# A change to a kernel

A Trainium2 kernel in Tile. Each change is traced through the code before it is run; then its result is given, and at the end why.

## The inputs

From the reference program:

~~~python
D_MODEL = 1024
BATCH = 1
SEQ = 1024
DEPTH = 2
DEC_BATCH = 8
DEC_SEQ = 8
PAST_LEN = 1024
PAGE_SIZE = 128
N_META = 16
CONV_WIDTH = 4
CHUNK = 64
BLOCK = 128
FRONT_PAD = BLOCK - N_META
DN_HEADS = 4
DN_DK = 128
DN_DV = 128
DN_QK = DN_HEADS * DN_DK
DN_V = DN_HEADS * DN_DV
DN_CONV = 2 * DN_QK + DN_V
SSM_HEADS = 4
SSM_HEADDIM = 64
SSM_GROUPS = 2
SSM_STATE = 128
SSM_INNER = SSM_HEADS * SSM_HEADDIM
SSM_BC = SSM_GROUPS * SSM_STATE
SSM_CONV = SSM_INNER + 2 * SSM_BC
SWA_Q_HEADS = 4
SWA_KV_HEADS = 2
SWA_HEAD_DIM = 64
SWA_Q = SWA_Q_HEADS * SWA_HEAD_DIM
SWA_KV = SWA_KV_HEADS * SWA_HEAD_DIM
WINDOW = 128
ROPE_THETA = 10000.0
D_MIX = DN_V + SSM_INNER + SWA_Q
D_FF = -(-8 * D_MODEL // (3 * 256)) * 256
IN_WIDTHS = (DN_CONV, DN_V, DN_HEADS, DN_HEADS, SSM_CONV, SSM_INNER, SSM_HEADS, SWA_Q, SWA_KV, SWA_KV)
D_IN = sum(IN_WIDTHS)
kernel_name = "hymba_style_deltanet_ssd_swa_decoder_step"
~~~

The reference program's inputs, by name, type and shape:

~~~text
x_prompt: float32 [1, 1024, 1024]
x_sample: float32 [8, 8, 1024]
state_dn: float32 [2, 8, 4, 128, 128]
state_dn_conv: float32 [2, 8, 3, 1536]
state_ssm: float32 [2, 8, 4, 64, 128]
state_ssm_conv: float32 [2, 8, 3, 768]
cache_swa_k: float32 [2, 8, 128, 2, 64]
cache_swa_v: float32 [2, 8, 128, 2, 64]
meta_tokens: float32 [16, 1024]
w_in: float32 [2, 1024, 3596]
dn_conv_w: float32 [2, 4, 1536]
dn_a_log: float32 [2, 4]
dn_dt_bias: float32 [2, 4]
dn_norm_w: float32 [2, 128]
ssm_conv_w: float32 [2, 4, 768]
ssm_conv_b: float32 [2, 768]
ssm_a_log: float32 [2, 4]
ssm_dt_bias: float32 [2, 4]
ssm_d: float32 [2, 4]
ssm_norm_w: float32 [2, 256]
swa_sinks: float32 [2, 4]
w_out: float32 [2, 1024, 1024]
g_pre_mix: float32 [2, 1024]
g_post_mix: float32 [2, 1024]
g_pre_ffn: float32 [2, 1024]
g_post_ffn: float32 [2, 1024]
w_ffn_in: float32 [2, 1024, 5632]
w_ffn_out: float32 [2, 2816, 1024]
~~~

## The kernel

This version passes the check below. Parts that the changes do not touch are left out, as marked.

~~~python
from contextlib import ExitStack
import numpy as np
import concourse.bass as bass
import concourse.tile as tile
from concourse import mybir
F32 = mybir.dt.float32
F16 = mybir.dt.float16
I32 = mybir.dt.int32
AF = mybir.ActivationFunctionType
ALU = mybir.AluOpType
AX = mybir.AxisListType
PSUM = bass.MemoryType.PSUM
DRAM = bass.MemoryType.DRAM
DEPTH = 2
NT = 9
NTOK = 1104
D = 1024
NF = 22
WS = 128.0
XS = 4.0
DS = 1.0 / (WS * XS)
GROUPS = ((0, 384), (384, 384), (768, 336))
RW = 1131
HT = NTOK // 2
CH = ((0, 256), (256, 296))
HB = ((0, 512), (1696, 1184))
HS = 0.5 * DS * DS * XS
NPL = 3
NPT = 3
EPS = 1e-6
def tsz(i):
    return 128 if i < 8 else 80
def const_arrays():
# ... lines 34 to 66 left out
    pos = np.concatenate([ar(1024), 1024 + np.tile(ar(8), 8), 1024 + ar(16), np.zeros(48, int)]).astype(f)
# ... lines 68 to 71 left out
    sn = np.concatenate([-sn, sn], 1).reshape(9, 128, 64).transpose(1, 0, 2).reshape(128, 576)
    csa = {"cs": cs, "swam": swam, "swt": swt}
    csb = {"sn": sn, "sws": sws.reshape(128, 384), "kva": kva}
    h = np.float16
    c16 = {"ident": np.eye(128, dtype=h)}
    for s in range(7):
        m = np.eye(128, dtype=h)
        i, jj = j[:, None], j[None, :]
        m = m - ((i >> (s + 1) == jj >> (s + 1)) & ((i >> s) & 1 == 1) & ((jj >> s) & 1 == 0)).astype(h)
        c16[f"m{s}"] = m
        if s == 0:
            c16["m0t"] = np.ascontiguousarray(m.T)
    def pack(d):
        off, o = {}, 0
        for n, a in d.items():
            off[n] = (o, a.shape[1])
            o += a.shape[1]
        return np.ascontiguousarray(np.concatenate(list(d.values()), 1)), off
    return pack(c32), pack(csa), pack(csb), pack(c16)
(C32, O32), (CSA, OSA), (CSB, OSB), (C16, O16) = const_arrays()
OSW = {n: (k,) + v for k, o in enumerate((OSA, OSB)) for n, v in o.items()}
IN_TILES = [c + h * 128 for h in range(4) for c in (0, 512, 1024, 1536)] + [2056 + t * 128 for t in range(6)]
NG = 23
NOW = -1.0
class Plan:
    HOP = {"T": 200.0, "V": 150.0, "S": 170.0, "G": 140.0, "D": 900.0}
    RATE = {"V": (1.04, 90.0), "S": (0.85, 55.0), "G": (2.1, 60.0)}
    def __init__(self):
        self.clk = dict.fromkeys("TVSGD", 0.0)
        self.wr = {}
        self.done = {}
        self.banks, self.start, self.acc = {}, {}, {}
        self.tasks = []
        self.last = 0.0
    @staticmethod
    def box(a):
        row, pn = a.ap[0]
        lo = a.offset % row if row else a.offset
        p0 = a.offset // row if row else 0
        hi = lo + 1 + sum((n - 1) * s for s, n in list(a.ap)[1:])
        b = 2 if a.dtype == F16 else 4
        return p0, p0 + pn, lo * b, hi * b
    def bank(self, tag):
        return min(self.acc.get(t, 0.0) for t in self.banks[tag]) if tag in self.banks else 0.0
    def take(self, tag, n, tile):
        b = self.banks.setdefault(tag, [""] * n)
        k = min(range(n), key=lambda k: self.acc.get(b[k], 0.0))
        name = tile.tensor.name
        self.start[name] = self.acc.get(b[k], 0.0)
        b[k] = name
        self.acc[name] = self.start[name]
    def note(self, k, name, out, ins, acc):
        t = max(self.clk[k], self.start.pop(out.tensor.name, 0.0))
        for a in ins:
            if a.space == DRAM:
                continue
            p0, p1, lo, hi = self.box(a)
            for q0, q1, l, h, w in self.wr.get(a.tensor.name, ()):
                if q0 < p1 and p0 < q1 and l < hi and lo < h:
                    t = max(t, w)
        n = 1
        for s in out.shape[1:]:
            n *= s
        if k == "T":
            if name == "transpose":
                n = ins[0].shape[0]
                c = n * (0.42 if ins[0].dtype == F16 else 0.84)
            else:
                c = n * (0.42 if ins[0].dtype == F16 else 1.68)
            e = t + c + 3
            self.clk[k] = e
        elif k == "D":
            b = out.shape[0] * n * 4
            self.clk[k] = t + 60 + b / 200.0
            e = t + 1500 + b / 200.0
        else:
            if name == "tensor_reduce":
                n = 1
                for s in ins[0].shape[1:]:
                    n *= s
            r, f = self.RATE[k]
            e = t + r * n + f
            if k == "S" and ins[0].dtype == F32 and ins[0].space != PSUM:
                e += 60
            if acc:
                e += 65
            self.clk[k] = e
        for a in [out] + ins:
            if a.tensor.name in self.acc:
                self.acc[a.tensor.name] = max(self.acc[a.tensor.name], e + self.HOP[k])
        if k != "D" or out.space != DRAM:
            for o in [out] + acc:
                if o.space == DRAM:
                    continue
                b = self.box(o)
                L = self.wr.setdefault(o.tensor.name, [])
                L[:] = [x for x in L if not (b[0] <= x[0] and x[1] <= b[1] and b[2] <= x[2] and x[3] <= b[3])]
                L.append(b + (e + self.HOP[k],))
            self.last = max(self.last, e + self.HOP[k])
    def engine(self, eng, k):
        plan = self
        class E:
            def __getattr__(self, name):
                f = getattr(eng, name)
                def call(*a, **kw):
                    r = f(*a, **kw)
                    aps = [x for x in list(a) + [v for n, v in kw.items() if n not in ("out", "accum_out")]
                           if isinstance(x, bass.AP)]
                    out = kw.get("out")
                    if out is None:
                        out, aps = aps[0], aps[1:]
                    plan.note(k, name, out, aps, [kw["accum_out"]] if "accum_out" in kw else [])
                    return r
                return call
        return E()
    def mark(self, *keys):
        for key in keys:
            self.done[key] = self.last
    def add(self, prio, gen):
        self.tasks.append([prio, 0.0, None, gen])
        self.tasks.sort(key=lambda x: x[0])
    def run(self, *until):
        done = self.done
        while not until or any(k not in done for k in until):
            now = self.clk["T"]
            best = None
            for x in self.tasks:
                w = x[2]
                ready = x[1]
                if type(w) is str:
                    ready = max(ready, self.bank(w))
                elif w is not None:
                    if callable(w):
                        if not w():
                            continue
                    else:
                        if any(k not in done for k in w):
                            continue
                        ready = x[1] = max([x[1]] + [done[k] for k in w])
                    x[2] = None
                if ready <= now + 30:
                    best = x
                    break
                if best is None or ready < first:
                    best, first = x, ready
            if best is None:
                if not until:
                    return
                raise RuntimeError("nothing can go on before " + str(until))
            self.last = now
            try:
                r = next(best[3])
            except StopIteration:
                self.tasks.remove(best)
                continue
            best[1], best[2] = self.last, None
            if r == NOW:
                best[1] = 0.0
            elif type(r) is str:
                best[1], best[2] = 0.0, r
            elif type(r) is float:
                best[1] = max(self.last, r)
            elif r is not None:
                best[2] = r
def build(tc, A, depth=DEPTH):
    nc = tc.nc
    P = Plan()
    V, S, G, T, DQ = (P.engine(e, k) for e, k in ((nc.vector, "V"), (nc.scalar, "S"), (nc.gpsimd, "G"),
                                                 (nc.tensor, "T"), (nc.sync, "D")))
    dma = DQ.dma_start
    mark, done = P.mark, P.done
    es = ExitStack()
    def pool(name, bufs=1, space=None, stack=es, **k):
        if space is not None:
            k["space"] = space
        if stack is not es:
            k["reuse_waits"] = "tile"
        return stack.enter_context(tc.tile_pool(name=name, bufs=bufs, **k))
    def act(out, in_, func=AF.Copy, **k):
        S.activation(out=out, in_=in_, func=func, **k)
    def stt(out, a, s, b, op0, op1):
        V.scalar_tensor_tensor(out, a, s, b, op0=op0, op1=op1)
    def tt(out, a, b, op):
        n = 1
        for x in out.shape[1:]:
            n *= x
        t = {k: max(P.clk[k], P.clk["T"]) + P.RATE[k][0] * n for k in "VG"}
        (V if t["V"] <= t["G"] else G).tensor_tensor(out, a, b, op=op)
    def vts(out, a, s1, s2=None, op0=ALU.mult, op1=None):
        if op1 is None:
            V.tensor_scalar(out, a, s1, s2, op0=op0)
        else:
            V.tensor_scalar(out, a, s1, s2, op0=op0, op1=op1)
    MUL, ADD, SUB, MAX = ALU.mult, ALU.add, ALU.subtract, ALU.max
    cpool = pool("const")
    lpool = pool("layer", 2)
    rawp = pool("raw", 2)
    wp = pool("w", 3)
    xnp = pool("xn")
    sm = pool("small", 2)
    abp = pool("ab", 2)
    bigp = pool("big", NG)
    psd = pool("psd", 2, PSUM)
    psm = pool("psm", 1, PSUM)
    drp = pool("dram", 1, DRAM)
    c32 = cpool.tile(list(C32.shape), F32, name="c32")
    c16 = cpool.tile(list(C16.shape), F16, name="c16")
    def K32(n):
        o, w = O32[n]
        return c32[:, o:o + w]
    def K16(n):
        o, w = O16[n]
        return c16[:, o:o + w]
    ident, U, U8, ONES, OB8, SEGM = (K32(n) for n in ("ident", "u", "u8", "ones", "ob8", "segm"))
    id16 = K16("ident")
    zd = drp.tile([depth, NTOK, 256], F32, name="zd")
    od = drp.tile([depth, NT, 128, D], F32, name="od")
    md = drp.tile([depth, NT, 128, 768], F32, name="md")
    xd = [drp.tile([NTOK, D], F32, name=f"xd{i}") for i in range(2 * depth)]
    def PS(tag):
        n = {"tr": 1, "inv": 2, "ch": 1, "o": 2}[tag]
        t = psm.tile([128, 512], F32, tag=tag, bufs=n, name="ps_" + tag)
        P.take(tag, n, t)
        return t
    def v4(p):
        return p.rearrange("p (a c) -> p a c", a=4)
    alt = [0]
    def pd(wide=False):
        if wide:
            alt[0] += 1
            k = alt[0] // 2 % 3
            if k:
                return PS("o" if k == 1 else "inv")
        return psd.tile([128, 512], F32, tag="d", name="pd")
    live = [0]
    def room(n):
        return lambda: live[0] + n <= NG
    def hold(n=1):
        live[0] += n
        assert live[0] <= NG, live[0]
    def free(n=1):
        live[0] -= n
    def big(shape, dt, name):
        return bigp.tile(shape, dt, tag="g", name=name)
    def later(key, fn, n=0):
        def g():
            yield (key,)
            fn()
            free(n)
            mark((key, "st"))
        P.add(0, g())
    wfree = {"w": 3, "w2": 0, "f": 0, "raw": 2}
    w2p = [None]
    slab = {}
    queue = []
    def want(key, src, n, where):
        queue.append((key, src, n, where))
    took, split = [0], [0]
    seven = [False]
    def load7(my, key, src):
        r = []
        seven[0] = True
        for z in range(2):
            yield lambda: wfree["raw"] > 0
            wfree["raw"] -= 1
            r.append(rawp.tile([128, 1024], F32, tag="raw", name="raw"))
            dma(r[z], src[z])
        seven[0] = False
        (a, b), (c, d) = ((t[:, :512], t[:, 512:]) for t in r)
        yield None
        for k in range(4):
# ... lines 343 to 345 left out
            w = (w2p[0] if where == "w2" else wp).tile([128, 2, 1024], F16, tag=where, name="wsp")
            def put(o, x):
                yield P.clk["V"]
                act(w[:, o, :512], x, scale=WS)
                stt(w[:, o, 512:], x, WS, w[:, o, :512], MUL, SUB)
# ... lines 351 to 371 left out
    def loader():
        while True:
# ... lines 374 to 381 left out
                continue
            wfree["raw"] -= 1
            raw = rawp.tile([128, 1024], F32, tag="raw", name="raw")[:, :n]
            dma(raw, src)
            yield None
            def avail():
                if split[0] != my:
                    return False
                if where == "f":
                    return ("ffn", key[1]) in done and wfree["w2"] + wfree["w"] + wfree["f"] > 0
                if where == "w":
                    return wfree["w"] > 0
                return live[0] < NG and (where == "g" or where in done)
            yield avail
            yield P.clk["V"]
            if where == "f":
                where = "w2" if wfree["w2"] else "w" if wfree["w"] else "f"
            elif where != "w":
                where = "g"
            if where == "g":
                hold()
            else:
                wfree[where] -= 1
            split[0] += 1
            pl, tag = {"g": (bigp, "g"), "f": (bigp, "g"), "w": (wp, "w"), "w2": (w2p[0], "w2")}[where]
            w = pl.tile([128, 2, n], F16, tag=tag, name="wsp")
            act(w[:, 0, :n], raw, scale=WS)
            stt(w[:, 1, :n], raw, WS, w[:, 0, :n], MUL, SUB)
            wfree["raw"] += 1
            slab[key] = (w, where)
            mark(key)
            yield NOW
    def drop(key):
        w, where = slab.pop(key)
        if where == "g":
            free()
        else:
            wfree[where] += 1
    def first_load(s):
        key = ("wA", 0, s)
        hold(2)
        raw = big([128, 1024], F32, "raw")
        dma(raw, A["wtA"][0, s].rearrange("p a b -> p (a b)"))
        yield None
        w = big([128, 2, 1024], F16, "wsp")
        act(w[:, 0], raw, scale=WS)
        stt(w[:, 1], raw, WS, w[:, 0], MUL, SUB)
        slab[key] = (w, "g")
        yield None
        free()
        mark(key)
    def rsqrt(x, C, n, mul, add, tag):
        a = sm.tile([128, n], F32, tag="rq_a" + tag, name="rqa")[:C]
        y = sm.tile([128, n], F32, tag="rq_y" + tag, name="rqy")[:C]
        t = sm.tile([128, n], F32, tag="rq_t" + tag, name="rqt")[:C]
        vts(a, x, mul, add, MUL, ADD)
        yi = y.bitcast(I32)
        vts(yi, a.bitcast(I32), 1, None, ALU.logical_shift_right)
        vts(yi, yi, -1, 0x5F3759DF, MUL, ADD)
        if n == 1:
            b = sm.tile([128, n], F32, tag="rq_b" + tag, name="rqb")[:C]
            vts(b, a, -0.5)
        yield None
        for _ in range(3):
            if n == 1:
                stt(t, y, y, b, MUL, MUL)
            else:
                V.tensor_tensor(t, y, y, op=MUL)
                stt(t, t, -0.5, a, MUL, MUL)
            stt(y, t, 1.5, y, ADD, MUL)
            yield None
        return y
    def squares(x, C, i, dst, ss, halves=False):
        z, c = 2, 64
        o = dst[:C, :, :, i * 128:i * 128 + 64]
        if halves:
            o = dst[:C, :, :, at2(i):at2(i) + 64]
            if i == 8:
                z, c = 4, 32
                o = dst[:C].rearrange("p k z (s c) -> p k (z s) c", s=2)[:, :, :, 512:544]
        act(o, x[:C].rearrange("p (a z c) -> p a z c", a=8, z=z), AF.Square, accum_out=ss[:C])
    def at2(i):
        return i % 2 * HT + i // 2 * 128
    def norm_t(xt, C, i, gb, dst, xs, tag, halves=False):
        ss = sm.tile([128, 1], F32, tag="ss" + tag, name="ss")
        squares(xt, C, i, dst, ss, halves)
        yield None
        r = yield from rsqrt(ss[:C], C, 1, 1.0 / (D * XS * XS), EPS / (XS * XS), tag)
        stt(xs[:C], xt[:C], r, gb[:C], MUL, MUL)
        yield None
        for hf in range(2):
            yield "tr" if hf == 0 else "ch"
            p = v4(PS("tr" if hf == 0 else "ch"))
            for a in range(4):
                T.transpose(p[:, a, :C], xs[:C, (hf * 4 + a) * 128:(hf * 4 + a + 1) * 128], ident[:C, :C])
            hi, lo = (dst[:, hf * 4:hf * 4 + 4, z] for z in range(2))
            pc = p[:, :, :C]
            if halves and i == 8:
                hi, lo = (t.rearrange("p k (s c) -> p k s c", s=2)[:, :, :, 512:] for t in (hi, lo))
                pc = pc.rearrange("p k (s c) -> p k s c", s=2)
            else:
                o = at2(i) if halves else i * 128
                hi, lo = (t[:, :, o:o + C] for t in (hi, lo))
            act(hi, pc)
            V.tensor_tensor(lo, pc, hi, op=SUB)
            yield NOW if hf == 0 else None
    def post_norm(C, gb, xt, m, i, dst, halves=False):
        ss = sm.tile([128, 1], F32, tag="ss2", name="ss2")
        squares(m, C, i, dst, ss, halves)
        yield None
        tt(m[:C], m[:C], gb[:C], MUL)
        r = yield from rsqrt(ss[:C], C, 1, 1.0 / D, EPS, "p")
        stt(xt[:C], m[:C], r, xt[:C], MUL, ADD)
        yield None
    def mm3(out, wh, wl, xh, xl, first, last):
        T.matmul(out, lhsT=wh, rhs=xh, start=first, stop=False)
        T.matmul(out, lhsT=wh, rhs=xl, start=False, stop=False)
        T.matmul(out, lhsT=wl, rhs=xh, start=False, stop=last)
    def mm3x(out, xh, xl, wh, wl, first, last):
        T.matmul(out, lhsT=xh, rhs=wh, start=first, stop=False)
        T.matmul(out, lhsT=xh, rhs=wl, start=False, stop=False)
        T.matmul(out, lhsT=xl, rhs=wh, start=False, stop=last)
    def dense_ws(p, w, xn, g):
        g0, gn = g
        for kt in range(8):
            mm3(p[:, :gn], w[:, 0, kt * 128:(kt + 1) * 128], w[:, 1, kt * 128:(kt + 1) * 128],
                xn[:, kt, 0, g0:g0 + gn], xn[:, kt, 1, g0:g0 + gn], kt == 0, kt == 7)
            if kt < 7:
                yield NOW
    def dense_tok(p, X, ws, i, n, kts=range(8)):
        C = tsz(i)
        for kt in kts:
            if ws[kt // 2] not in slab:
                yield (ws[kt // 2],)
            w = slab[ws[kt // 2]][0]
            o = (kt % 2) * n
            xh, xl = X(kt, 0, i * 128, C), X(kt, 1, i * 128, C)
            mm3x(p[:C, :n], xh, xl, w[:, 0, o:o + n], w[:, 1, o:o + n], kt == kts[0], kt == kts[-1])
            if kt != kts[-1]:
                yield NOW
    def rope_tile(qkv, i, C, L):
        cs, sn = (L.KSW(n)[:C, i * 64:i * 64 + 64] for n in ("cs", "sn"))
        x = qkv[:C, :384].rearrange("p (h e d) -> p h e d", e=2, d=32)
        t1, t2 = (abp.tile([128, 6, 2, 32], F32, tag="a", name="rp")[:C] for _ in range(2))
# ... lines 526 to 534 left out
    def put_mixed(mx, c0, n, ps, p0=0, pn=128, view=None):
        hi = mx[p0:p0 + pn, 0, c0:c0 + n]
        lo = mx[p0:p0 + pn, 1, c0:c0 + n]
        if view is not None:
            hi, lo = view(hi), view(lo)
        act(hi, ps, scale=XS)
        stt(lo, ps, XS, hi, MUL, SUB)
    def seqv(a):
        return a.rearrange("p (b s) -> p b s", b=8)
    class Layer:
        pass
    LY = [Layer() for _ in range(depth + 1)]
# ... lines 547 to 574 left out
    def load_g(l, k, t):
        dma(t, A["gains"][l, k:k + 1, :].partition_broadcast(128))
        return t
    def put_hid(L, c, h, k, a, tail):
        if tail:
            d = L.hid[c][:, 1024:1184].rearrange("p (z s c) -> p z s c", z=2, s=2)[:, :, h]
            a = a[:, 256:]
        else:
            o = HB[h][k]
            d = L.hid[c][:, o:o + 512].rearrange("p (z c) -> p z c", z=2)
            a = a[:, :256]
        act(d[:, 0], a)
        tt(d[:, 1], a, d[:, 0], SUB)
    def hid_at(L, c, z, i):
        o = 1024 + z * 80 if i == 8 else HB[i % 2][i // 4] + z * 256 + i // 2 % 2 * 128
        return L.hid[c][:, o:o + tsz(i)]
    def combos(L, it, own):
# ... lines 592 to 596 left out
        def put(d, f):
            act(d[:, :, 0], f)
            tt(d[:, :, 1], f, d[:, :, 0], SUB)
        def part(x, q):
            return x[:, :, :, q * 128:min(q * 128 + 128, HT)]
        def temps(q):
            n = 128 if q < 4 else 40
            return (tm[:, t, :4 * n].rearrange("p (k c) -> p k c", k=4) for t in range(2))
        for q in it:
            f, g = temps(q)
            a11, a12, a21, a22 = (part(xv[s, b], q) for s in range(2) for b in range(2))
            yield tuple(("xn2", l, i) for i in range(2 * q, min(2 * q + 2, NT)))
            tt(g, a21[:, :, 1], a22[:, :, 1], ADD)
            tt(f, a21[:, :, 0], a22[:, :, 0], ADD)
# ... lines 611 to 637 left out
    def dense():
        for L in LY[:depth]:
# ... lines 640 to 644 left out
            for i in range(NT):
                C = tsz(i)
# ... lines 647 to 666 left out
            for i in range(NT):
                C = tsz(i)
                p = pd()
                yield from dense_tok(p, lambda kt, z, a, n: L.xn[:, kt, z, a:a + n], wB, i, 268)
                act(L.bt[:C, i], p[:C, 256:268], scale=DS)
                if i == NT - 1:
                    mark(("tokB", l))
                zt = L.swp.tile([128, 256], F32, tag="zt", bufs=2, name="zt")
# ... lines 675 to 706 left out
            def mx(kt, z, a, n):
                return L.mixed[kt][:, z, a:a + n]
            part = range(NT - NPT, NT)
            for hf in range(2):
                yield tuple(wo[hf * 4:hf * 4 + 4])
                for i in part:
                    C = tsz(i)
# ... lines 714 to 716 left out
                    for q in range(2):
                        a = abp.tile([128, 256], F32, tag="a", name="mo")
# ... lines 719 to 727 left out
            L.xn2 = xnp.tile([128, 8, 2, NTOK], F16, tag="xn", name="xn")
            mark(("gains", l))
            for i in range(NT):
                C = tsz(i)
# ... lines 732 to 759 left out
            free(8)
            P.add(0, when([("xn2", l, i) for i in range(NT)], lambda: free(2)))
            yield (("ffn", l),)
            for k, c in [(k, c) for k in range(2) for c in range(NPL)]:
# ... lines 764 to 768 left out
                for h in range(2):
# ... lines 770 to 781 left out
                    a = abp.tile([128, 384], F32, tag="a", name="a")[:, :gn]
# ... lines 783 to 797 left out
            U = big([128, 2, HT], F32, "U")
# ... lines 799 to 801 left out
            for c in range(NPL, NF):
# ... lines 803 to 806 left out
                for n, (sl, o) in ((1, (0, 0)), (2, (0, 1)), (6, (1, 0)), (5, (1, 1)), (7, (2, 0)), (3, (2, 1)),
# ... lines 808 to 810 left out
                    p = [PS(t) if t != "d" else psd.tile([128, 512], F32, tag="d", name="pd") for t in
                         (("d", "d"), ("inv", "inv"), ("o", "o"), ("tr", "ch"))[turn % 4]]
                    turn += 1
                    for kt in range(4):
                        wh, wl = (w[:, z * 512 + kt * 128:z * 512 + kt * 128 + 128] for z in range(2))
                        x = ops[n][:, kt]
                        for z in range(2):
                            for q, (c0, cn) in zip(p, CH):
                                T.matmul(q[:, :cn], lhsT=wh, rhs=x[:, z, c0:c0 + cn], start=kt + z == 0, stop=False)
                        for q, (c0, cn) in zip(p, CH):
                            T.matmul(q[:, :cn], lhsT=wl, rhs=x[:, 0, c0:c0 + cn], start=False, stop=kt == 3)
                        if kt < 3:
                            yield NOW
                    if o or sl == 3:
                        drop(("wi", l, c, sl))
                    for k, (q, (c0, cn)) in enumerate(zip(p, CH)):
# ... lines 827 to 831 left out
                        elif n == 2:
                            V.tensor_tensor(b1, q, ua, op=ADD)
                            a = abp.tile([128, 384], F32, tag="a", name="a")[:, :cn]
# ... lines 835 to 848 left out
                        else:
                            V.tensor_tensor(ua, q, ua, op=ADD)
                            a = abp.tile([128, 384], F32, tag="a", name="a")[:, :cn]
# ... lines 852 to 863 left out
            for qd in range(4):
                ws = [("w2", l, qd, s) for s in range(6)]
                for i in range(NT):
                    C = tsz(i)
# ... lines 868 to 872 left out
                    for kt in range(NF):
# ... lines 874 to 879 left out
                        if kt % 3 == 2:
                            yield NOW
                        if i == NT - 1 and (kt % 4 == 3 or kt == NF - 1):
                            drop(ws[kt // 4])
                        if qd == 3 and i == NT - 1:
                            free()
                    if qd < 3:
                        mq = abp.tile([128, 256], F32, tag="a", name="mq")
# ... lines 888 to 891 left out
                    else:
                        L.mq[i] = L.fp.tile([128, 256], F32, tag="mq", bufs=3, name="mq")
# ... lines 894 to 897 left out
    def norm0(L, it):
        for i in it:
            C = tsz(i)
            yield room(1)
            hold()
            xt = big([128, D], F32, "xt")
            dma(xt[:C], A["x"][i * 128:i * 128 + C, :])
            yield None
            yield (("gb0",),)
            yield from norm_t(xt, C, i, L.gb0, L.xn, xt, "n")
            free()
            mark(("xn", 0, i))
    def softmax(s, C, sink, tag):
        H = s.shape[1]
        nm = sm.tile([128, 4], F32, tag="nm" + tag, name="nm")[:C, :H]
        V.tensor_reduce(nm, s, axis=AX.X, op=MAX)
        V.tensor_tensor(nm, nm, sink, op=MAX)
        es_ = sm.tile([128, 4], F32, tag="es" + tag, name="es")[:C, :H]
        V.tensor_tensor(es_, sink, nm, op=SUB)
        vts(nm, nm, -1.0)
        yield None
        dn = sm.tile([128, 4], F32, tag="dn" + tag, name="dn")[:C, :H]
        for h in range(H):
            act(s[:, h], s[:, h], AF.Exp, bias=nm[:, h:h + 1], accum_out=dn[:, h:h + 1])
        act(es_, es_, AF.Exp)
        yield None
        V.tensor_tensor(dn, dn, es_, op=ADD)
        V.reciprocal(dn, dn)
        return dn
    def swa_in(L):
        l, swp = L.l, L.swp
        for i in range(NT):
            C = tsz(i)
# ... lines 931 to 937 left out
            kT = L.kT[i] = swp.tile([128, 128], F32, tag="kT", bufs=3, name="kT")
            qT = L.qT[i] = swp.tile([128, 2, 128], F32, tag="qT", bufs=2, name="qT")
# ... lines 940 to 949 left out
            s = swp.tile([128, 4, 256], F32, tag="s", bufs=2, name="s")[:C, :, :nk]
# ... lines 951 to 965 left out
    def swa_out(L):
        l, swp = L.l, L.swp
        for i in range(NT):
            C = tsz(i)
# ... lines 970 to 991 left out
            ot = swp.tile([128, 4, 64], F32, tag="ot", bufs=2, name="ot")
# ... lines 993 to 1018 left out
        snk = swp.tile([128, 1], F32, name="snk")
        dma(snk, A["snk"][l])
        qb = swp.tile([128, 8, 4, 8], F32, name="qb")
# ... lines 1022 to 1027 left out
        s = swp.tile([128, 2, 192], F32, name="ssm")
# ... lines 1029 to 1046 left out
        pts = swp.tile([128, 2, 2, 128], F32, name="pts")
# ... lines 1048 to 1063 left out
        o1 = swp.tile([128, 2, 128], F32, name="o1")
        V.tensor_copy(o1, po[:, 0:2])
        V.tensor_tensor(o1, o1, pn[:, 0:2], op=ADD)
        o2 = swp.tile([128, 2, 64], F32, name="o2")
        vts(o2, o1[:, :, 0:64], kva[:, 0:1])
        stt(o2, o1[:, :, 64:128], kva[:, 1:2], o2, MUL, ADD)
        V.tensor_tensor(o2, o2, rd.unsqueeze(2).to_broadcast([128, 2, 64]), op=MUL)
# ... lines 1071 to 1088 left out
    def gates(L):
        l, gp = L.l, L.gp
        def g9(name, n, gp=gp):
            return gp.tile([128, NT, n], F32, tag=name, bufs=1, name=name)
# ... lines 1093 to 1099 left out
        x12, e12, q12 = (g9(n, 12, L.swp) for n in ("x12", "e12", "q12"))
        V.tensor_tensor(x12, bt, vec[:, 0:12].unsqueeze(1).to_broadcast([128, NT, 12]), op=ADD)
        stt(e12, x12, -1.0, x12, MUL, MAX)
        yield None
        act(e12, e12, AF.Exp, scale=-1.0)
        yield None
        vts(s12, e12, 2.0, None, ADD)
        V.reciprocal(s12, s12)
        yield None
        V.tensor_tensor(s12, s12, e12, op=MUL)
        V.tensor_tensor(q12, s12, s12, op=MUL)
        yield None
        vts(e12, q12, 1.0 / 15)
        for c in (13, 11, 9, 7, 5, 3):
            stt(e12, e12, 1.0 / c, q12, ADD, MUL)
            yield None
        stt(e12, e12, 1.0, s12, ADD, MUL)
        vts(q12, x12, 0.0, None, MAX)
        yield None
        stt(s12, e12, 2.0, q12, MUL, ADD)
# ... lines 1120 to 1122 left out
        na = sm.tile([128, 8], F32, tag="na", name="na")
        act(na, vec[:, 12:20], AF.Exp)
        yield None
        vts(beta, beta, 0.5, 0.5, MUL, ADD)
        vts(na, na, -1.0)
        gg = g9("gg", 8)
        V.tensor_tensor(gg, s12[:, :, 4:12], na.unsqueeze(1).to_broadcast([128, NT, 8]), op=MUL)
        gs = gp.tile([128, 9, 8], F32, tag="gs", bufs=1, name="gs")
        V.tensor_tensor(gs[:80], gg[:80, 8:9, :].to_broadcast([80, 9, 8]),
# ... lines 1132 to 1156 left out
        V.tensor_tensor(dec, gt, gc, op=SUB)
# ... lines 1158 to 1160 left out
        nE = L.nE = g9("nE", 4)
        vts(nE, E[:, :, 0:4], -1.0)
        decb = L.decb = g9("decb", 4)
        V.tensor_tensor(decb, dec[:, :, 0:4], beta, op=MUL)
# ... lines 1165 to 1168 left out
    N_ = RW - 3
    def conv_dense(L, ci, cc, then):
# ... lines 1171 to 1176 left out
        R = None
        for k, g in enumerate(GROUPS):
            p = pd()
            yield from dense_ws(p, w, L.xn, g)
            if k == 0:
                R = big([128, RW], F32, "R")
# ... lines 1183 to 1218 left out
        yield from then(u, t)
    def compact(u, o):
        V.tensor_copy(seqv(o[:, 0:64]), bass.AP(u.tensor, u.offset + 1043, [list(u.ap[0]), [11, 8], [1, 8]]))
        V.tensor_copy(o[:, 64:80], u[:, 1024:1040])
        return o
    def lt_make(lt, p, L, ths, C):
        n = len(ths)
        for k, (i, h) in enumerate(ths):
            act(lt[:, k], p[:C, k, :C], AF.Relu, bias=L.gc[:C, i, h:h + 1], scale=-1.0)
        act(lt, lt, AF.Exp, scale=-1.0)
        mk = U[:, None, :] if C == 128 else U8[:80, None, :]
        G.tensor_tensor(lt, lt, mk.to_broadcast([C, n, C]), op=MUL)
    QUADS = ((0, 1, 2, 3), (4, 5, 6, 7), (8,))
    PAIRS = ((0, 1), (2, 3), (4, 5), (6, 7), (8,))
    def col(X, i):
        return X["c"] if i == 8 else X["u"][:, i * 128:i * 128 + 128]
    def dn_x(L, h, nm):
        def then(u, tmp):
            l, H = L.l, L.HS[h]
            X = H[nm] = {"u": u, "c": compact(u, L.gp.tile([128, 80], F32, tag="c" + nm, bufs=3, name="c" + nm))}
            if nm == "v":
                free()
                mark((nm, l, h))
                yield None
                return
            a = L.gp.tile([128, NT], F32, tag="ss" + nm, bufs=3, name="ss" + nm)
            V.memset(a, 1.0)
            act(tmp[:, 0:1024], u[:, 0:1024], AF.Square)
            act(tmp[:, 1024:1104], X["c"], AF.Square)
            yield None
            yield "tr"
            p = PS("tr")
            for i in range(NT):
                T.matmul(p[:tsz(i), i:i + 1], lhsT=tmp[:, i * 128:i * 128 + tsz(i)], rhs=ONES[:, 0:1], start=True,
                         stop=True)
            V.tensor_copy(a[:, 0:8], p[:, 0:8])
            V.tensor_copy(a[:80, 8:9], p[:80, 8:9])
            H["ss" + nm] = a
            yield None
            free()
            if nm == "q":
                mark((nm, l, h))
                return
            vts(a, a, EPS, None, ADD)
            b2, d2 = (L.gp.tile([128, NT], F32, tag=n, bufs=3, name=n) for n in ("b2", "d2"))
            V.reciprocal(d2, a)
            V.tensor_tensor(b2, d2, L.beta[:, :, h], op=MUL)
            V.tensor_tensor(d2, d2, L.decb[:, :, h], op=MUL)
            H["b2"], H["d2"] = b2, d2
            mark((nm, l, h))
            yield None
            rk = yield from rsqrt(a, 128, NT, 1.0, 0.0, "k")
            sk = H["sk"] = L.gp.tile([128, NT], F32, tag="sk", bufs=3, name="sk")
            V.tensor_tensor(sk, a, rk, op=MUL)
            mark(("sk", l, h))
            yield None
        return then
    outst = [0, 0]
    def dn_inv(L, w, it):
        l, dnp, gc = L.l, L.dnp, L.gc
        def t4(tag, dt=F32, bufs=1):
            return dnp.tile([128, 4, 128], dt, tag=tag if bufs > 1 else tag + w, bufs=bufs, name=tag)
        for h, b in it:
            H = L.HS[h]
            C, n = tsz(b[0]), len(b)
            yield (("gates", l),)
            yield "inv"
            p = v4(PS("inv"))
            for k, i in enumerate(b):
                T.transpose(p[:, k, :C], gc[:C, i, h:h + 1].to_broadcast([C, 128]), ident[:C, :C])
            M = t4("M")[:C, :n, :C]
            for k, i in enumerate(b):
                act(M[:, k], p[:C, k, :C], AF.Relu, bias=gc[:C, i, h:h + 1], scale=-1.0)
            yield None
            act(M, M, AF.Exp, scale=-1.0)
            mk = U[:, None, :] if C == 128 else U8[:80, None, :]
            G.tensor_tensor(M, M, mk.to_broadcast([C, n, C]), op=MUL)
            yield None
            yield (("q", l, h), ("k", l, h))
            G.tensor_tensor(M, M, H["b2"][:C, b[0]:b[0] + n].unsqueeze(2).to_broadcast([C, n, C]), op=MUL)
            yield None
            yield lambda: outst[0] < 3
            outst[0] += 1
            yield "inv"
            pk = v4(PS("inv"))
            for k, i in enumerate(b):
                T.matmul(pk[:C, k, :C], lhsT=col(H["k"], i), rhs=col(H["q"], i), start=True, stop=True)
            at = t4("at", bufs=3)[:C, :n, :C]
            V.tensor_tensor(at, pk[:C, :n, :C], M, op=MUL)
            yield NOW
            yield "inv"
            pk = v4(PS("inv"))
            for k, i in enumerate(b):
                T.matmul(pk[:C, k, :C], lhsT=col(H["k"], i), rhs=col(H["k"], i), start=True, stop=True)
            V.tensor_tensor(M, pk[:C, :n, :C], M, op=MUL)
            yield None
            G.affine_select(out=M, in_=M, pattern=[[0, n], [-1, C]], compare_op=ALU.not_equal, fill=1.0, base=0,
                            channel_multiplier=1)
            yield None
            Mh = t4("Mh", F16)[:C, :n, :C]
            act(Mh, M)
            yield None
            lv = 7 if C == 128 else 4
            def mk(s):
                return K16(s)[:C, None, :C].to_broadcast([C, n, C])
# ... lines 1324 to 1328 left out
            TT = t4("TT", F16)[:C, :n, :C]
# ... lines 1330 to 1332 left out
            W = t4("W", F16)[:C, :n, :C]
# ... lines 1334 to 1362 left out
            for k in range(n):
                T.matmul(pm[:C, k, :C], lhsT=Mh[:, k], rhs=Tm[:, k], start=True, stop=False)
                T.matmul(pm[:C, k, :C], lhsT=Ml[:, k], rhs=Tm[:, k], start=False, stop=True)
            stt(W, pm[:C, :n, :C], -1.0, id16[:C, None, :C].to_broadcast([C, n, C]), MUL, ADD)
            yield None
# ... lines 1368 to 1371 left out
            TF = t4("TF", bufs=3)[:C, :n, :C]
# ... lines 1373 to 1377 left out
    def dn_prep(L):
        l, gc = L.l, L.gc
        for h in range(4):
            H = L.HS[h]
            for b in PAIRS:
                C, n = tsz(b[0]), len(b)
                yield (("q", l, h), ("k", l, h), ("v", l, h), ("sk", l, h), ("gates", l))
                yield lambda: outst[1] < 2
                outst[1] += 1
                X = big([128, 4, 2, 128], F32, "prep")
# ... lines 1388 to 1401 left out
                for k, i in enumerate(b):
                    act(kd[:C, k], p[:C, k], scale=H["d2"][:C, i:i + 1])
                    act(vt[:C, k], p[:C, 2 + k], scale=H["sk"][:C, i:i + 1])
                    H["X"][i] = (qe[:, k], kd[:, k], vt[:, k])
                mark(("prep", l, h, b[0]))
                yield None
    def dn_chain(L):
# ... lines 1409 to 1412 left out
        for h in range(4):
            H = L.HS[h]
            Sst = dnp.tile([128, 128], F32, tag="S", bufs=2, name="S")
            V.memset(Sst, 0.0)
            for qd, b in enumerate(QUADS):
                og = None
                C = tsz(b[0])
                for k, i in enumerate(b):
# ... lines 1421 to 1434 left out
                    r = dnp.tile([128, 128], F32, tag="r", bufs=1, name="r")
# ... lines 1436 to 1440 left out
                    else:
                        for s in range(8):
                            T.matmul(p1[:, :128], lhsT=kq[:, s], rhs=Sb[:, s], start=s == 0, stop=s == 7)
                        qs = dnp.tile([128, 128], F32, tag="qs", bufs=1, name="qs")
# ... lines 1445 to 1459 left out
                    y = dnp.tile([128, 128], F32, tag="y", bufs=1, name="y")
                    act(y[:C], p2[:C, :128])
                    yield None
                    if og is None:
                        if 3 * h + qd > 1:
                            yield (("oq", l, 3 * h + qd - 2),)
                        yield "o"
                        og = v4(PS("o"))
                    Sn = dnp.tile([128, 128], F32, tag="S", bufs=2, name="S")
                    yield "ch"
                    p5 = PS("ch")
                    if C == 128:
                        T.matmul(p5[:, :128], lhsT=kd, rhs=y, start=True, stop=True)
                        stt(Sn, Sst, gl[:, i, h:h + 1], p5[:, :128], MUL, ADD)
                        tn = P.last
                        T.matmul(og[:, k], lhsT=qe, rhs=Sst, start=True, stop=False)
                        T.matmul(og[:, k], lhsT=at, rhs=y, start=False, stop=True)
                    else:
                        T.matmul(p5[:, :128], lhsT=kd[64:80], rhs=y[64:80], start=True, stop=True)
# ... lines 1479 to 1515 left out
    def dn_gate(L, h, qd, b, og):
        l, dnp, H = L.l, L.dnp, L.HS[h]
        C, n = tsz(b[0]), len(b)
# ... lines 1519 to 1521 left out
        sso = sm.tile([128, 4], F32, tag="sso", name="sso")
        src = og
        if C != 128:
            src = dnp.tile([128, 2, 128], F32, tag="on", bufs=2, name="on")
            V.tensor_tensor(src[:C, 0], og[:C, 0], H["qs"][:C], op=ADD)
        jk = sm.tile([128, 128], F32, tag="jk", bufs=1, name="jk")
        for k in range(n):
            act(jk[:C], src[:C, k], AF.Square, accum_out=sso[:C, k:k + 1])
        eq = sm.tile([128, 4], F32, tag="eq", name="eq")
        vts(eq[:C, :n], H["ssq"][:C, b[0]:b[0] + n], EPS, EPS * 128 * 128, ADD, MUL)
        yield None
        V.tensor_tensor(sso[:C, :n], sso[:C, :n], eq[:C, :n], op=ADD)
        f = yield from rsqrt(sso[:C, :n], C, n, 1.0 / 128, 0.0, "o")
        for k0 in range(0, n, 2):
            m = min(2, n - k0)
            on = dnp.tile([128, 2, 128], F32, tag="on", bufs=2, name="on")
# ... lines 1538 to 1547 left out
            g_ = dnp.tile([128, 2, 128], F32, tag="on", bufs=2, name="g_")[:, :m, :C]
# ... lines 1549 to 1555 left out
    def ssm_x(L, t):
        def then(u, tmp):
            free()
            L.sx[t] = {"u": u, "c": compact(u, L.gp.tile([128, 80], F32, tag=f"cx{t}", bufs=1, name=f"cx{t}"))}
            mark(("sx", L.l, t))
            yield None
        return then
    def ssm_pre(L, it):
        l, ssp, sx, vec = L.l, L.ssp, L.sx, L.vec
        def r2(tag, bufs=1):
            return ssp.tile([128, 4, 64], F32, tag=tag, bufs=bufs, name=tag)
        yield tuple(("sx", l, t) for t in range(6)) + (("gates", l),)
        for i in it:
            C = tsz(i)
# ... lines 1570 to 1575 left out
            lt = ssp.tile([128, 4, 128], F32, tag="lt", bufs=3, name="lt")[:C, :, :C]
# ... lines 1577 to 1582 left out
            xk = ssp.tile([128, 512], F32, tag="xk", bufs=3, name="xk")
# ... lines 1584 to 1609 left out
    def ssm_seq(L):
# ... lines 1611 to 1615 left out
        nwy = sm.tile([128, 2], F32, tag="nwy", name="nwy")
        act(nwy, L.nw[:, 1:3], scale=XS * 0.5 * DS)
        hT = ssp.tile([128, 256], F32, tag="hT", bufs=2, name="hT")
        V.memset(hT, 0.0)
        hs = None
        for i in range(NT):
            C = tsz(i)
# ... lines 1623 to 1630 left out
            y = ssp.tile([128, 4, 64], F32, tag="y4", bufs=3, name="y4")
            eb = E[:C, i, 4:8].unsqueeze(2).to_broadcast([C, 4, 64])
            h2 = ssp.tile([128, 256], F32, tag="hT", bufs=2, name="hT")
# ... lines 1634 to 1706 left out
    def ssm_gate(L, i, y, nwy):
        l, C = L.l, tsz(i)
        yield (("y", l, i),) + ((("ssm", l, i - 2),) if i > 1 else ())
        yf = y[:C].rearrange("p h d -> p (h d)")
        ss = sm.tile([128, 2], F32, tag="ssy", name="ssy")
        jk = sm.tile([128, 128], F32, tag="jk", bufs=1, name="jk")
        for g in range(2):
            act(jk[:C], yf[:, g * 128:g * 128 + 128], AF.Square, scale=0.5 * DS, accum_out=ss[:C, g:g + 1])
        yield None
        r = yield from rsqrt(ss[:C], C, 2, 1.0 / 128, EPS, "y")
        yg = y[:C].rearrange("p (g r) d -> p g (r d)", g=2)
        V.tensor_tensor(yg, yg, r.unsqueeze(2).to_broadcast([C, 2, 128]), op=MUL)
# ... lines 1719 to 1732 left out
    def out_post(L, i, m, xt):
        l, C = L.l, tsz(i)
        yield (("out", l, i), ("gains", l))
        yield from post_norm(C, L.gpo, xt, m, i, L.xn2, True)
        dma(xd[2 * l][i * 128:i * 128 + C, :], xt[:C])
        yield from norm_t(xt, C, i, L.gpf, L.xn2, m, "x", True)
        free(2)
        mark(("xn2", l, i))
    def ffn_post(L, it):
        l, fp = L.l, L.fp
        yield (("hids", l),)
        for i in it:
            C = tsz(i)
            if i > 1:
                yield (("fp", l, i - 2), (("x", l, i - 2), "st"))
            if i == 0:
                L.gq = load_g(l, 3, fp.tile([128, D], F32, tag="gb", bufs=1, name="gb"))
                if not L.last:
                    L.gn = load_g(l + 1, 0, fp.tile([128, D], F32, tag="gb2", bufs=1, name="gb2"))
                    LY[l + 1].xn = xnp.tile([128, 8, 2, NTOK], F16, tag="xn", name="xn")
                mark(("gain2", l))
            yield tuple((("mq", l, i, q), "st") for q in range(3)) + (("gain2", l),)
            mt = fp.tile([128, D], F32, tag="mt", name="mt")
            dma(mt[:C, 0:768], md[l, i, :C, :])
            xt = fp.tile([128, D], F32, tag="xt", bufs=2, name="xt")
# ... lines 1758 to 1771 left out
    def setup(L):
        l = L.l
        yield (("wA", 0, 3) if L.first else ("dense", l - 1),)
        for n, shp in (("cw", [128, 18, 5]), ("vec", [128, 28]), ("nw", [128, 3])):
            t = lpool.tile(shp, F32, tag="lp_" + n, name="lp_" + n)
# ... lines 1777 to 1781 left out
        for n in ("csa", "csb"):
            L.csw.append(big([128, A[n].shape[1]], F32, n))
            dma(L.csw[-1], A[n])
        mark(("csw", l))
# ... lines 1786 to 1791 left out
        L.nwd = sm.tile([128, 1], F32, tag="nwd", name="nwd")
        act(L.nwd, L.nw[:, 0:1], scale=0.5 * DS * XS)
        mark(("coll", l))
    def when(keys, fn):
        yield keys
        fn()
    L = LY[0]
    L.xn = xnp.tile([128, 8, 2, NTOK], F16, tag="xn", name="xn")
# ... lines 1800 to 1802 left out
    L = LY[0]
    it = iter(range(NT))
    L.gb0 = big([128, D], F32, "gb0")
    P.add(0, norm0(L, it))
# ... lines 1807 to 1817 left out
    P.add(3, loader())
    P.add(0, when([("xn", 0, i) for i in range(NT)], free))
    mark(("gb0",))
    P.add(9, dense())
    P.add(1, setup(L))
    for L in LY[:depth]:
        l = L.l
        mx_st = ExitStack()
        L.gp = pool("gp", 1, stack=mx_st)
        L.coll = L.gp.tile([128, 18, 27], F32, tag="coll", bufs=1, name="coll")
# ... lines 1828 to 1832 left out
        P.add(1, gates(L))
        P.run(("swaend", l), ("gates", l), *((("zt", l, i), "st") for i in range(NT)))
        sub.close()
        sub = ExitStack()
        L.ssp = pool("ssm", 1, stack=sub)
        it = iter(range(NT))
        P.add(1, ssm_pre(L, it))
        P.add(1, ssm_pre(L, it))
# ... lines 1841 to 1861 left out
        L.st = L.stp.tile([128, 3, 4, 2, HT], F16, name="st")
# ... lines 1863 to 1870 left out
        if not L.last:
            P.add(1, setup(LY[l + 1]))
        it = iter(range(NT))
        P.add(0, ffn_post(L, it))
        P.add(0, ffn_post(L, it))
        P.run(("dense", l), *(x for i in range(NT) for x in (("fp", l, i), (("x", l, i), "st"))))
        wfree["w2"] = wfree["f"] = 0
        free()
# ... lines 1879 to 1881 left out
OUTS = {
# ... lines 1883 to 1886 left out
def prep(inp):
    a = {k: np.asarray(v) for k, v in inp.items()}
    f = np.float32
    L = a["w_in"].shape[0]
# ... lines 1891 to 1939 left out
def make(arrays, depth=DEPTH):
    import concourse.bacc as bacc
    nc = bacc.Bacc("TRN2", target_bir_lowering=False, num_devices=1)
    A = {n: nc.dram_tensor(n, a.shape, mybir.dt.from_np(a.dtype), kind="ExternalInput").ap()
         for n, a in arrays.items()}
    for n, s in OUTS.items():
        A[n] = nc.dram_tensor(n, s, F32, kind="ExternalOutput").ap()
    with tile.TileContext(nc) as tc:
        build(tc, A, depth)
    return nc
def kernel(**inputs):
    from concourse.bass_utils import run_bass_kernel_spmd
    arrays = prep(inputs)
    nc = make(arrays)
    r = run_bass_kernel_spmd(nc, [arrays], core_ids=[0])
    return post(r.results[0])
~~~

## The check

Each version is built for the chip and then run in the instruction-level simulator with its race detector on. The run must end, and the outputs must be finite and agree with the reference within bounds. A version can fail by a data race, a semaphore race, a deadlock, NaN or inf, wrong values, a read of memory that it has not written, or a refusal by the build. The simulator fills memory that was never written with NaN and refuses most reads of bytes that still belong to an earlier tile. Tile gives a tile its slot at its first write; tiles of one tag take their slots in the order in which the code first writes them, while other ready work may be reordered; a deadlock over slots is found when the kernel is built. The race detector takes semaphore waits and drains, with what follows from them, as order. Queue order serves between TensorE's matmuls and transposes, except in the row-tile case below; on another engine it does not order a compute instruction's write after an earlier compute instruction's read, whatever the distance. It also counts as data races, when nothing orders them, two engines on one PSUM bank and 32-partition quadrant, reads included; two matmuls from different row tiles of one tiling mode into one bank and quadrant; and two Pool instructions in which different Q7 cores both read or both write the same 16 partitions, the cores being counted from each operand's start partition. A wait on an engine's compute instruction covers its earlier compute instructions. Most reads of SBUF or PSUM bytes last written under another tensor's name are refused, padding included.

## Change 1, to the kernel above

~~~diff
--- before.py
+++ after.py
@@ -120,7 +120,7 @@
         self.start[name] = self.acc.get(b[k], 0.0)
         b[k] = name
         self.acc[name] = self.start[name]
-    def note(self, k, name, out, ins, acc):
+    def note(self, k, name, out, ins, acc, slow=False):
         t = max(self.clk[k], self.start.pop(out.tensor.name, 0.0))
         for a in ins:
             if a.space == DRAM:
@@ -155,6 +155,8 @@
                 e += 60
             if acc:
                 e += 65
+            if slow:
+                e += 165.0 * n + 170
             self.clk[k] = e
         for a in [out] + ins:
             if a.tensor.name in self.acc:
@@ -180,7 +182,8 @@
                     out = kw.get("out")
                     if out is None:
                         out, aps = aps[0], aps[1:]
-                    plan.note(k, name, out, aps, [kw["accum_out"]] if "accum_out" in kw else [])
+                    plan.note(k, name, out, aps, [kw["accum_out"]] if "accum_out" in kw else [],
+                              kw.get("op") is ALU.pow)
                     return r
                 return call
         return E()
@@ -282,6 +285,9 @@
     def K16(n):
         o, w = O16[n]
         return c16[:, o:o + w]
+    MHALF, HALF = (cpool.tile([128, NT], F32, name="half") for _ in range(2))
+    G.memset(MHALF, -0.5)
+    G.memset(HALF, 0.5)
     ident, U, U8, ONES, OB8, SEGM = (K32(n) for n in ("ident", "u", "u8", "ones", "ob8", "segm"))
     id16 = K16("ident")
     zd = drp.tile([depth, NTOK, 256], F32, name="zd")
@@ -430,26 +436,15 @@
         yield None
         free()
         mark(key)
+    def power(out, a, half):
+        n = out.shape[-1]
+        G.tensor_tensor(out, a, (HALF if half > 0 else MHALF)[:a.shape[0], :n], op=ALU.pow)
     def rsqrt(x, C, n, mul, add, tag):
-        a = sm.tile([128, n], F32, tag="rq_a" + tag, name="rqa")[:C]
         y = sm.tile([128, n], F32, tag="rq_y" + tag, name="rqy")[:C]
-        t = sm.tile([128, n], F32, tag="rq_t" + tag, name="rqt")[:C]
-        vts(a, x, mul, add, MUL, ADD)
-        yi = y.bitcast(I32)
-        vts(yi, a.bitcast(I32), 1, None, ALU.logical_shift_right)
-        vts(yi, yi, -1, 0x5F3759DF, MUL, ADD)
-        if n == 1:
-            b = sm.tile([128, n], F32, tag="rq_b" + tag, name="rqb")[:C]
-            vts(b, a, -0.5)
-        yield None
-        for _ in range(3):
-            if n == 1:
-                stt(t, y, y, b, MUL, MUL)
-            else:
-                V.tensor_tensor(t, y, y, op=MUL)
-                stt(t, t, -0.5, a, MUL, MUL)
-            stt(y, t, 1.5, y, ADD, MUL)
-            yield None
+        G.tensor_scalar(y, x, mul, add, op0=MUL, op1=ADD)
+        yield None
+        power(y, y, -0.5)
+        yield None
         return y
     def squares(x, C, i, dst, ss, halves=False):
         z, c = 2, 64
@@ -1267,9 +1262,8 @@
             H["b2"], H["d2"] = b2, d2
             mark((nm, l, h))
             yield None
-            rk = yield from rsqrt(a, 128, NT, 1.0, 0.0, "k")
             sk = H["sk"] = L.gp.tile([128, NT], F32, tag="sk", bufs=3, name="sk")
-            V.tensor_tensor(sk, a, rk, op=MUL)
+            power(sk, a, 0.5)
             mark(("sk", l, h))
             yield None
         return then
~~~

### Trace

1. The hunks in order.
 - `note` takes a new argument `slow`; this is planner arithmetic only.
 - `if slow: e += 165.0 * n + 170` adds time to the planner's clock for one engine.
 - The engine wrapper passes `kw.get("op") is ALU.pow`.
 - Two new tiles `MHALF, HALF`, shape [128, 9] F32, come from `cpool`, both with `name="half"`. Two Pool memsets fill them.
 - `power` is new: one Pool `tensor_tensor` with `ALU.pow`. `rsqrt` becomes a Pool `tensor_scalar` and a `power`; tags `rq_a*`, `rq_t*`, `rq_b*` go, `rq_y*` stays.
 - `dn_x` for k: the `rsqrt(..., "k")` and multiply become `power(sk, a, 0.5)`. Tag `sk` in `gp` stays, bufs 3.

2. Planner hunks. `n` in `note` is the product of the free shape of `out`: 1 for a token norm, up to 4 for `sso`, 9 for `sk`. At 9 the extra is 165*9+170 = 1655 on clock "G". This alters which task generator goes next and which engine `tt` picks between V and G. It alters issue order and the order in which tiles of one tag take their slots, not the data dependencies, which Tile derives from the accesses. `kw.get("op")` is None for calls without `op`, and `None is ALU.pow` is false. Nothing on the device comes from this hunk directly.

3. Wrapper on `G.memset(MHALF, -0.5)`. The call has no `out` keyword, so `out, aps = aps[0], aps[1:]`, which needs the tile to count as an AP. `V.memset(Sst, 0.0)` passes a whole tile the same way through the same wrapper. `G` is bound at the top of `build`, before the new lines. Names resolve.

4. Operands of `power`. `out`, `a` and the constant are [C, n] F32. For the token norm, n is 1 and the slice is `MHALF[:C, :1]`; for `ssy`, n is 2; for `sso`, up to 4; for `sk`, 9, the full width. No slice passes 9 columns or 128 rows. All sit in SBUF: `ss`, `sso`, `a` come from `sm` or `L.gp`, so the Trainium skill's PSUM page, which bars GpSimd from PSUM, is respected. The new `G.tensor_scalar(y, x, mul, add, ...)` reads the same `x`, also SBUF. Whether Pool takes `pow` as the op of a two-tensor instruction the Trainium skill does not say; the cost term of 165 ns per element suggests a slow path that was measured, but that is no proof.

5. Values. `rsqrt` previously returned (x*mul+add)^-0.5, by a bit trick and three Newton steps. The new form gives the same quantity. Token norms pass a positive `add`. The "o" call passes 0.0, but `sso` had `eq` added, which holds (`ssq` + EPS) times EPS*128*128. For `sk`, the old result was a * a^-0.5 = a^0.5, now computed directly; `a` starts with `V.memset(a, 1.0)`, so rows 80 to 127 of column 8 hold 1 and then get EPS. No negative base, no unwritten row. In-place `power(y, y, -0.5)` has output and input on the same bytes element by element, within each core's own partitions.

6. Order around the Pool pair. The second instruction reads what the first wrote in the same 16-partition shares, starting at partition 0 each time, and Tile tracks that RAW on `y`. Readers of `y` are V `stt` and `tensor_tensor`, which get waits through the same tracking. The removed tiles had no reader outside `rsqrt`. `sk` is read where `H["sk"]` is used, in `dn_prep`, after the mark `("sk", l, h)`; the write is traced before it.

7. The constants' slots. `cpool = pool("const")` takes the default `bufs=1`. The line is `MHALF, HALF = (cpool.tile([128, NT], F32, name="half") for _ in range(2))`, with no `tag`. Do the two tiles have a slot each? Tiles of one tag share `bufs` slots, and a tag not given falls back on the tile's name. Inside the generator there is no assigned variable per tile; the only name is "half", the same for both. Elsewhere in this file untagged tiles of a one-buffer pool that must live together carry different names: `c32` and `c16` in this very pool, and `xd` with `name=f"xd{i}"`. Pairs made by a generator, like `b2, d2`, carry `tag=n` with n different, and `t1, t2` use tag "a" in `abp`, which has 2 buffers. So here tag "half" has one slot and two tiles.

8. Running that slot by hand. First write: `G.memset(MHALF, -0.5)` takes slot 0. Second: `G.memset(HALF, 0.5)` needs slot 0 again, so it must follow MHALF's release. The release depends on all accessors of MHALF, and those include every `power(y, y, -0.5)` traced later: `norm0` at layer 0, `dn_gate`, `ssm_gate`, `out_post`, `ffn_post` and the layer 1 norms.

9. Might the scheduler reorder its way out, running all MHALF readers first and the HALF memset last? Take HALF's first reader: `power(sk, a, 0.5)` in `dn_x`, layer 0, head 0. It needs the HALF memset for its data. `act(vt[:C, k], p[:C, 2 + k], scale=H["sk"][:C, i:i + 1])` in `dn_prep` reads `sk`, and those prepared tiles feed `dn_chain`, hence `og`. `dn_gate` then does `act(jk[:C], src[:C, k], AF.Square, accum_out=sso...)` on that `og`, and `f = yield from rsqrt(sso...)` reads MHALF. So the MHALF reader depends on `sk`, `sk` on the HALF memset, the HALF memset on MHALF's release, and the release on that reader. The cycle is made of data and slot edges, so no order of ready work breaks it. Parts of `dn_chain` and `dn_gate` are left out, but the printed `src = og` and the printed `rsqrt` call carry the link.

10. Is there a second tile of the pool that could give room? The `bufs` count is per tag, so free SBUF elsewhere does not help: 2 tiles, 1 slot. Space itself is no issue at 36 bytes of payload per partition.

11. Weighing. The Pool arithmetic, shapes, values and cross-engine order hold on the printed lines; the legality of `pow` on Pool stays open and would be a refusal. The single slot for two constants that are both live for the whole kernel is met on every schedule. The forecast is that the build's scheduler gets stuck waiting for the slot of "half" and reports a deadlock.

Verdict before the run: it deadlocks (chance of passing: 8 in 100).

### Result

The version deadlocked.

~~~text
DeadlockException: Deadlock detected!
Tile half_90 (needed by I-92, InstMemset from kernel.py::179) is waiting for a slot of tag 'half' (without tag= or offset=, a tile's tag is its name) of pool 'const' (bufs=1); all of that tag's slots are held by half_89.
Tile ssk_6388 (needed by I-6389, InstMemset from kernel.py::179) is waiting for a slot of tag 'ssk' (without tag= or offset=, a tile's tag is its name) of pool 'gp' (bufs=3); all of that tag's slots are held by ssk_2900, ssk_3750, ssk_5025.
Tile ssq_6724 (needed by I-6725, InstMemset from kernel.py::179) is waiting for a slot of tag 'ssq' (without tag= or offset=, a tile's tag is its name) of pool 'gp' (bufs=3); all of that tag's slots are held by ssq_3281, ssq_4042, ssq_5248.
Tile eq_4890 (needed by I-4891, InstTensorScalarPtr from kernel.py::179) is waiting for a slot of tag 'eq' (without tag= or offset=, a tile's tag is its name) of pool 'small' (bufs=2); all of that tag's slots are held by eq_4464, eq_4745.
Tile ps_tr_3621 (needed by I-3622, InstMatmult from kernel.py::179) is waiting for a slot of tag 'tr' of pool 'psm' (bufs=1); all of that tag's slots are held by ps_tr_3599.
Tile wsp_3937 (needed by I-3938, InstActivation from kernel.py::179) is waiting for a slot of tag 'w' of pool 'w' (bufs=3); all of that tag's slots are held by wsp_3300, wsp_3500, wsp_3739.
Tile raw_3940 (needed by I-3941, InstDMACopy from kernel.py::179) is waiting for a slot of tag 'raw' (without tag= or offset=, a tile's tag is its name) of pool 'raw' (bufs=2); all of that tag's slots are held by raw_3503, raw_3742.
Tile pd_3862 (needed by I-3863, InstMatmult from kernel.py::179) is waiting for a slot of tag 'd' of pool 'psd' (bufs=2); all of that tag's slots are held by pd_3706, pd_3783.
If the tiles on a line above must be live at the same time, raise bufs= for their tag or give some of them another tag.
  line 1947, in kernel: nc = make(arrays)
  line 1941, in make: with tile.TileContext(nc) as tc:
~~~

## Trying a fix

Steps 7 to 9 found this fault: half_90, needed by the memset I-92, waits for the one slot of tag 'half' in pool 'const' (bufs=1), held by half_89. Both constants stay live, so each needs its own slot, here through its own tag; the other waits listed likely follow from that one.

~~~diff
--- before.py
+++ after.py
@@ -286,5 +286,5 @@
         o, w = O16[n]
         return c16[:, o:o + w]
-    MHALF, HALF = (cpool.tile([128, NT], F32, name="half") for _ in range(2))
+    MHALF, HALF = (cpool.tile([128, NT], F32, name=n) for n in ("mhalf", "half"))
     G.memset(MHALF, -0.5)
     G.memset(HALF, 0.5)
~~~

With the names mhalf and half the tags differ, so each constant has a slot for the whole kernel and the HALF memset waits for no release. The cost is one more small padded tile in the const pool, which SBUF must hold. What stays open is whether Pool takes pow, how exact it is, and whether the changed planner order meets another slot deadlock. The build got past tracing, which favours the repair. Chance of passing: 82 in 100.

The patched version passed the check.

The run confirms that two names give two slots, and that Pool `pow`, its values and the changed planner order pass the check; the patched version was not run on a chip. The patch cures the fault and gives up no part of the change and no overlap, only the space of a second small constant. That the other waits followed from the first was a guess, which their absence now supports.

## Why change 1 failed

Without `tag=`, a tile's tag is its name, and `pool("const")` gives each tag one buffer. Two tiles of one such tag cannot both stay live when a reader of the first needs data from the second. Before the change `rsqrt` took its constants as immediates, and the two printed tiles of this pool, `c32` and `c16`, had names of their own. The link through `dn_chain` rests partly on left-out lines.

On a chip. The build stops while the instructions are being ordered, so no program exists and nothing reaches a chip.

The trace in hindsight. The forecast was right, and for the real cause. Steps 7 to 9 decided it, and they hold.

Step 4 left open whether Pool takes `pow`. The patched version keeps that line and passed the check, so the build and the simulator accept it; no run on a chip is shown. Step 9 rested partly on left-out lines of `dn_chain`, and said so.

To carry over. When a change makes several tiles without `tag=`, in one comprehension or elsewhere, compare the number that share a name and must be live together with the `bufs` of that tag. With bufs=1, if two share a name and a reader of the first depends on the second, the build cannot order them; different names, different tags or a larger `bufs` give each its slot.
